# A change to a kernel

A Trainium2 kernel in Tile. Each change is traced through the code before it is run; then its result is given, and at the end why.

## The inputs

From the reference program:

~~~python
D_MODEL = 1024
BATCH = 1
SEQ = 1024
DEPTH = 1
DEC_BATCH = 1
DEC_SEQ = 256
PAST_LEN = 128
F32 = jnp.float32
N_MIXERS = 4
EXPAND = 2
E_WIDTH = EXPAND * D_MODEL
NORM_EPS = 1e-6
CHUNK = 64
HG_DK = 128
HG_HEADS = E_WIDTH // HG_DK
HG_DV = E_WIDTH // HG_HEADS
HY_EMB = 33
HY_BANDS = (HY_EMB - 1) // 2
HY_FH = 64
HY_INNER = 2
HY_SHORT = 3
HY_FAST_DECAY = 0.3
HY_SLOW_DECAY = 1.5
HY_TARGET = 1e-2
HY_FILTER_SCALE = 0.05
RT_HEADS = 4
RT_QK = D_MODEL
RT_DK = RT_QK // RT_HEADS
RT_DV = E_WIDTH // RT_HEADS
RT_ROPE_BASE = 10000.0
LRU_CONV = 4
LRU_BLOCKS = 16
LRU_BS = E_WIDTH // LRU_BLOCKS
LRU_C = 8.0
N_HG = len(range(0, DEPTH, N_MIXERS))
N_HY = len(range(1, DEPTH, N_MIXERS))
N_RT = len(range(2, DEPTH, N_MIXERS))
N_LRU = len(range(3, DEPTH, N_MIXERS))
kernel_name = 'hybrid_bidir_interleaved_encoder'
~~~

The reference program's inputs, by name, type and shape:

~~~text
x_prompt: float32 [1, 1024, 1024]
x_sample: float32 [1, 256, 1024]
c_prompt: float32 [1, 1024]
c_sample: float32 [1, 1024]
ada_w: float32 [1, 1024, 3072]
ada_b: float32 [1, 3072]
norm_g: float32 [1, 1024]
final_g: float32 [1024]
hg_lb: float32 [2, 2048]
hg_w_in: float32 [1, 1024, 10240]
hg_norm_g: float32 [1, 128]
hg_w_out: float32 [1, 2048, 1024]
hy_w_in: float32 [0, 1024, 8192]
hy_b_in: float32 [0, 8192]
hy_conv_w: float32 [0, 3, 6144]
hy_conv_b: float32 [0, 6144]
hy_f_w1: float32 [0, 33, 64]
hy_f_b1: float32 [0, 64]
hy_f_w2: float32 [0, 2, 64, 64]
hy_f_b2: float32 [0, 2, 64]
hy_f_wout: float32 [0, 64, 4096]
hy_f_freq: float32 [0, 64]
hy_skip: float32 [0, 2048]
hy_w_out: float32 [0, 2048, 1024]
rt_w_in: float32 [0, 1024, 6144]
rt_gn_g: float32 [0, 2048]
rt_w_out: float32 [0, 2048, 1024]
lru_w_in: float32 [0, 1024, 4096]
lru_conv_w: float32 [0, 4, 2048]
lru_conv_b: float32 [0, 2048]
lru_gate_w: float32 [0, 2, 2, 16, 128, 128]
lru_gate_b: float32 [0, 2, 2, 2048]
lru_lambda: float32 [0, 2, 2048]
lru_w_out: float32 [0, 2048, 1024]
~~~

## The kernel

This version passes the check below.

~~~python
import itertools
from contextlib import ExitStack
import concourse.bass as bass
import concourse.tile as tile
from concourse import bass_utils, mybir
from concourse.masks import make_identity
from concourse._compat import with_exitstack
F32 = mybir.dt.float32
F32R = mybir.dt.float32r
BF16 = mybir.dt.bfloat16
U32 = mybir.dt.uint32
AF = mybir.ActivationFunctionType
ALU = mybir.AluOpType
PE = mybir.EngineType.PE
PSUM = bass.MemoryType.PSUM
DRAM = bass.MemoryType.DRAM
P = 128
D = 1024
KT = D // P
E = 2048
NH = 16
TP = 1024
TS = 256
T = TP + TS
NT = T // P
C = 64
EPS = 1e-6
SEGS = ((0, 512), (512, 512), (1024, 256))
HP = 400
PACE = 1.25
PACE_LAST = 0.8
PACE_TAIL = 0.9
LEAD = 5
FIRST = (0, 8)
LAST = (7, 9)
@with_exitstack
def kernel_body(
    ctx: ExitStack,
    tc: tile.TileContext,
    x_prompt: bass.AP,
    x_sample: bass.AP,
    c_prompt: bass.AP,
    c_sample: bass.AP,
    ada_w: bass.AP,
    ada_b: bass.AP,
    norm_g: bass.AP,
    final_g: bass.AP,
    hg_lb: bass.AP,
    hg_w_in: bass.AP,
    hg_norm_g: bass.AP,
    hg_w_out: bass.AP,
    y_prompt: bass.AP,
    y_sample: bass.AP,
):
    nc = tc.nc
    pe, act, dve, pool, sp = nc.tensor, nc.scalar, nc.vector, nc.gpsimd, nc.sync
    w_in = hg_w_in[0].rearrange("(k p) n -> p k n", p=P)
    xs = [x_prompt[0, j * P:(j + 1) * P, :] for j in range(TP // P)] + \
         [x_sample[0, j * P:(j + 1) * P, :] for j in range(TS // P)]
    ys = [y_prompt[0, j * P:(j + 1) * P, :] for j in range(TP // P)] + \
         [y_sample[0, j * P:(j + 1) * P, :] for j in range(TS // P)]
    const = ctx.enter_context(tc.tile_pool(name="const", bufs=1))
    dram = ctx.enter_context(tc.tile_pool(name="dram", bufs=1, space=DRAM))
    ps = ctx.enter_context(tc.tile_pool(name="ps", bufs=1, space=PSUM))
    u_dram = dram.tile([P, NH - 1, T], F32, name="u_dram")
    u_last = dram.tile([P, 1, T], F32, name="u_last")
    gate_dram = dram.tile([2, D], F32, name="gate_dram")
    def pj_bank(name):
        return ps.tile([P, 512], F32, tag="pj", bufs=3, name=name)
    def tu_bank(name):
        return ps.tile([P, 512], F32, tag="tu", bufs=2, name=name)
    ident = const.tile([P, P], F32, name="ident")
    make_identity(nc, ident)
    eps_t = const.tile([P, 1], F32, name="eps_t")
    pool.memset(eps_t, EPS)
    ones_r = const.tile([P, P], F32R, name="ones_r")
    dve.memset(ones_r.bitcast(F32), 1.0 / P)
    lbT = const.tile([P, 2 * NH + 1], F32, name="lbT")
    f_scale = const.tile([P, NH], F32, name="f_scale")
    f_bias = const.tile([P, NH], F32, name="f_bias")
    k_bias = const.tile([P, NH], F32, name="k_bias")
    k_scale = const.tile([P, NH], F32, name="k_scale")
    ng_half = const.tile([P, 1], F32, name="ng_half")
    mod = const.tile([P, 2 * KT, 2], F32, name="mod")
    csT = const.tile([P, KT, 32], F32, name="csT")
    wp = tc.alloc_tile_pool(name="wp", bufs=1, side="right")
    hpool = tc.alloc_tile_pool(name="hpool", bufs=1, side="right")
    h_hi = [hpool.tile([P, KT, sl], F32R, name=f"h_hi{i}") for i, (_, sl) in enumerate(SEGS)]
    h_lo = [hpool.tile([P, KT, sl], F32R, name=f"h_lo{i}") for i, (_, sl) in enumerate(SEGS)]
    def load_w(src, name):
        raw = wp.tile([P, 1024], F32, tag="raw", bufs=2, name=f"{name}_r")
        a, b = src.shape[1], src.shape[2]
        sp.dma_start(raw.rearrange("p (a b) -> p a b", a=a), src)
        hi = wp.tile([P, 1024], F32R, tag="whi", bufs=3, name=f"{name}_h")
        lo = wp.tile([P, 1024], F32R, tag="wlo", bufs=3, name=f"{name}_l")
        act.copy(hi, raw)
        pool.tensor_tensor(lo, raw, hi.bitcast(F32), ALU.subtract)
        return (hi.rearrange("p (a b) -> p a b", a=a), lo.rearrange("p (a b) -> p a b", a=a))
    order = []
    for e in range(NH):
        order += [("q", e), ("ff", e)]
        if e % 2 == 0:
            order.append(("v", e))
        order += [("fb", e), ("z", e)]
    col = {"q": 0, "ff": E, "fb": 2 * E, "z": 4 * E}
    ready = {}
    def fetch(i):
        if i >= len(order):
            return
        kind, e = order[i]
        if kind == "v":
            ready[i] = [load_w(w_in[:, 4 * j:4 * j + 4, 3 * E + e * P:3 * E + (e + 2) * P],
                               f"wv{e}_{j}") for j in range(2)]
        else:
            c = col[kind] + e * P
            ready[i] = load_w(w_in[:, :, c:c + P], f"w{kind}{e}")
    p0 = tc.alloc_tile_pool(name="p0", bufs=1)
    crow = p0.tile([2, D], F32, name="crow")
    sp.dma_start(crow[0:1], c_prompt)
    sp.dma_start(crow[1:2], c_sample)
    aws = []
    for k in range(KT):
        aw = p0.tile([P, 2 * D], F32, tag="aw", bufs=4, name=f"aw{k}")
        sp.dma_start(aw, ada_w[0, k * P:(k + 1) * P, :2 * D])
        aws.append(aw)
        if k == 0:
            lbrow = p0.tile([2 * NH + 1, P], F32, name="lbrow")
            sp.dma_start(lbrow[:2 * NH], hg_lb.rearrange("l (h p) -> (l h) p", p=P))
            sp.dma_start(lbrow[2 * NH:], hg_norm_g)
            abn = p0.tile([24, P], F32, name="abn")
            sp.dma_start(abn[:16], ada_b[0, :2 * D].rearrange("(a p) -> a p", p=P))
            sp.dma_start(abn[16:], norm_g.rearrange("o (a p) -> (o a) p", p=P))
    pool.memset(csT, 0.0)
    cs_ps = tu_bank("cs_ps")
    for k in range(KT):
        pe.transpose(cs_ps[:, 2 * k:2 * k + 2], crow[:, k * P:(k + 1) * P], ident[:2, :2])
    act.activation(csT[:, :, 0:2], cs_ps[:, :2 * KT].rearrange("p (k c) -> p k c", c=2), AF.Silu)
    lb_ps = tu_bank("lb_ps")
    pe.transpose(lb_ps[:, :2 * NH + 1], lbrow, ident[:2 * NH + 1, :2 * NH + 1])
    pe.transpose(lb_ps[:, 64:88], abn, ident[:24, :24])
    dve.tensor_copy(lbT, lb_ps[:, :2 * NH + 1])
    abT = p0.tile([P, 24, 1], F32, name="abT")
    dve.tensor_copy(abT, lb_ps[:, 64:88].unsqueeze(2))
    mod_acc = pj_bank("mod_acc")
    for k in range(KT):
        for j in range(4):
            pe.matmul(mod_acc[32 * j:32 * j + 32, :], csT[:, k, :], aws[k][:, j * 512:(j + 1) * 512],
                      start=k == 0, stop=k == KT - 1)
    mrow = p0.tile([P, 512], F32, name="mrow")
    dve.tensor_copy(mrow, mod_acc)
    mod_ps = tu_bank("mod_ps")
    for c in range(4):
        pe.transpose(mod_ps[:, c * P:(c + 1) * P], mrow[:, c * P:(c + 1) * P], ident)
    mod4 = mod.rearrange("p (j c) r -> p c j r", c=4)
    dve.tensor_copy(mod4, mod_ps.rearrange("p (c j r) -> p c j r", c=4, r=32)[:, :, :, 0:2])
    dve.tensor_tensor(mod, mod, abT[:, :16].broadcast_to([P, 16, 2]), ALU.add)
    dve.tensor_scalar_add(mod[:, KT:], mod[:, KT:], 1.0)
    dve.tensor_tensor(mod[:, KT:], mod[:, KT:], abT[:, 16:].broadcast_to([P, KT, 2]), ALU.mult)
    xp_bank = itertools.cycle((("sc", 2), ("sc", 2), ("tu", 2), ("tu", 2), ("ob", 1)))
    def load_x(si):
        s0, sl = SEGS[si]
        grp = 0 if s0 < TP else 1
        xt = []
        for j in range(s0 // P, (s0 + sl) // P):
            xj = p0.tile([P, D], F32, tag="xj", bufs=7, name=f"xj{j}")
            sp.dma_start(xj, xs[j])
            sq = p0.tile([P, D], F32, tag="sq", bufs=1, name=f"sq{j}")
            ssum = p0.tile([P, 1], F32, tag="ssum", bufs=4, name=f"ssum{j}")
            act.activation(sq, xj, AF.Square, accum_out=ssum)
            rst = p0.tile([P, 1], F32, tag="rst", bufs=4, name=f"rst{j}")
            act.activation(rst, ssum, AF.Sqrt, bias=eps_t, scale=1.0 / D)
            dve.reciprocal(rst, rst)
            dve.tensor_scalar_mul(xj, xj, rst)
            xt.append(xj)
        for k in range(KT):
            tag, bufs = next(xp_bank)
            xp = ps.tile([P, 512], F32, tag=tag, bufs=bufs, name=f"xp{si}_{k}")
            for i, xj in enumerate(xt):
                pe.transpose(xp[:, i * P:(i + 1) * P], xj[:, k * P:(k + 1) * P], ident)
            hv = p0.tile([P, 512], F32, tag="hv", bufs=3, name=f"hv{si}_{k}")
            act.activation(hv[:, :sl], xp[:, :sl], AF.Identity,
                           bias=mod[:, k, grp:grp + 1], scale=mod[:, KT + k, grp:grp + 1])
            hi = h_hi[si][:, k, :]
            dve.tensor_copy(hi, hv[:, :sl])
            (dve if k % 2 else pool).tensor_tensor(h_lo[si][:, k, :], hv[:, :sl],
                                                   hi.bitcast(F32), ALU.subtract)
    for si in range(3):
        load_x(si)
        if si < 2:
            fetch(si)
    def gate_rows():
        aws, acc = {}, []
        def load(k):
            aws[k] = wp.tile([P, 1024], F32, tag="raw", bufs=2, name=f"awg{k}")
            sp.dma_start(aws[k], ada_w[0, k * P:(k + 1) * P, 2 * D:])
        def step(k):
            if k == 0:
                acc.append(pj_bank("gacc"))
            for j in range(4):
                pe.matmul(acc[0][32 * j:32 * j + 32, :256], csT[:, k, :], aws[k][:, j * 256:(j + 1) * 256],
                          start=k == 0, stop=k == KT - 1)
            if k < KT - 1:
                load(k + 1)
                return
            grow = pp.tile([P, 512], F32, tag="kt", bufs=2, name="grow")
            gb_ = grow[:, 256:]
            dve.memset(gb_, 0.0)
            for j in range(4):
                for c in range(2):
                    sp.dma_start(gb_[32 * j + c:32 * j + c + 1],
                                 ada_b[:, 2 * D + j * 256:2 * D + (j + 1) * 256])
            dve.tensor_tensor(grow[:, :256], gb_, acc[0][:, :256], ALU.add)
            for j in range(4):
                sp.dma_start(gate_dram[:, j * 256:(j + 1) * 256], grow[32 * j:32 * j + 2, :256])
        load(0)
        return [lambda k=k: step(k) for k in range(KT)]
    e0 = p0.tile([P, NH], F32, name="e0")
    e1 = p0.tile([P, NH], F32, name="e1")
    mx = p0.tile([P, NH], F32, name="mx")
    dve.tensor_tensor(mx, lbT[:, :NH], lbT[:, NH:2 * NH], ALU.max)
    dve.tensor_tensor(e0, lbT[:, :NH], mx, ALU.subtract)
    dve.tensor_tensor(e1, lbT[:, NH:2 * NH], mx, ALU.subtract)
    act.activation(e0, e0, AF.Exp)
    act.activation(e1, e1, AF.Exp)
    dve.tensor_tensor(e1, e1, e0, ALU.add)
    dve.reciprocal(e1, e1)
    dve.tensor_tensor(e0, e0, e1, ALU.mult)
    dve.tensor_scalar(f_scale, e0, -0.5, 0.5, ALU.mult, ALU.add)
    dve.tensor_tensor(f_bias, e0, f_scale, ALU.add)
    dve.tensor_scalar_mul(k_bias, f_scale, 0.5)
    dve.tensor_scalar_mul(k_scale, f_scale, -0.5)
    dve.tensor_scalar_mul(ng_half, lbT[:, 2 * NH:2 * NH + 1], 0.5)
    p0.release()
    pp = tc.alloc_tile_pool(name="pp", bufs=1)
    reset = pp.tile([P, 512], BF16, name="reset")
    pool.memset(reset, 1.0)
    pool.memset(reset.rearrange("p (n c) -> p n c", c=C)[:, :, 0:1], 0.0)
    m_fw = pp.tile([P, P], F32, name="m_fw")
    m_bw = pp.tile([P, P], F32, name="m_bw")
    pool.memset(m_fw, 1.0)
    pool.memset(m_bw, 1.0)
    pool.affine_select(m_fw, m_fw, pattern=[[1, P]], compare_op=ALU.is_ge, fill=0.0,
                       base=0, channel_multiplier=-1)
    pool.affine_select(m_bw, m_bw, pattern=[[-1, P]], compare_op=ALU.is_ge, fill=0.0,
                       base=0, channel_multiplier=1)
    a_bw = pp.tile([P, 4, P], F32, name="a_bw")
    pool.memset(a_bw, 0.0)
    def t4(tag, bufs, name, si, dt=F32):
        w = SEGS[si][1]
        return pp.tile([P, w], dt, tag=f"{tag}_{w}", bufs=bufs[0] if w == 512 else bufs[1], name=name)
    def chunks(t):
        return t.rearrange("p (n c) -> p n c", c=C)
    def halves(t):
        return t.rearrange("p (n a c) -> p n a c", a=2, c=C)
    v_t, g_t, k_t, q_t, z_t = {}, {}, {}, {}, {}
    f_t, dec_t, a_t, s_t = {}, {}, {}, {}
    def evac_gate(d):
        def f(e, si, acc):
            g = t4("g", (6, 3), f"g{e}_{d}_{si}", si)
            ins = act.activation(g, acc, AF.Tanh, scale=0.5)
            k = t4("k", (3, 2), f"k{e}_{d}_{si}", si)
            pool.tensor_scalar(k, g, k_scale[:, e:e + 1], k_bias[:, e:e + 1], ALU.mult, ALU.add)
            g_t[e, d, si], k_t[e, d, si] = g, k
            return ins
        return f
    def evac_silu(tag, dst):
        def f(e, si, acc):
            t = t4(tag, (3, 1) if tag == "q" else (2, 1), f"{tag}{e}_{si}", si)
            ins = act.activation(t, acc, AF.Tanh, scale=0.5)
            dve.scalar_tensor_tensor(t, t, 1.0, acc, ALU.add, ALU.mult)
            dst[e, si] = t
            return ins
        return f
    evac = {"q": evac_silu("q", q_t), "z": evac_silu("z", z_t), "ff": evac_gate(0), "fb": evac_gate(1)}
    seg_order = {"q": (0, 1, 2), "z": (1, 0, 2), "ff": (0, 1, 2), "fb": (1, 0, 2)}
    def project(kind, e, w, segs):
        hi, lo = w
        for si in segs:
            s0, sl = SEGS[si]
            acc = pj_bank(f"p{kind}{e}_{si}")
            n = 0
            for k in range(KT):
                for a, h in ((hi, h_hi), (hi, h_lo), (lo, h_hi)):
                    pe.matmul(acc[:, :sl], a[:, k, :], h[si][:, k, :],
                              start=n == 0, stop=n == 3 * KT - 1)
                    n += 1
                if k == KT - 1:
                    with tc.high_priority(offset=HP):
                        last = evac[kind](e, si, acc[:, :sl])
                yield 0.65 * sl / 512
        if kind in ("ff", "fb") and (len(segs) == 3 or segs == (2,)):
            with tc.issue_after(last.ins):
                gates(e, 0 if kind == "ff" else 1)
    def project_v(e, w):
        for t in range(NT):
            acc = pj_bank(f"pv{e}_{t}")
            si = min(t // 4, 2)
            c = slice(t * P - SEGS[si][0], (t + 1) * P - SEGS[si][0])
            n = 0
            for k in range(KT):
                hi, lo = w[k // 4]
                for h, a in ((h_hi, hi), (h_hi, lo), (h_lo, hi)):
                    pe.matmul(acc[:, :2 * P], h[si][:, k, c], a[:, k % 4, :],
                              start=n == 0, stop=n == 3 * KT - 1)
                    n += 1
                if k == KT - 1:
                    with tc.high_priority(offset=HP):
                        v = pp.tile([P, 2 * P], F32, tag="v", bufs=11, name=f"vt{e}_{t}")
                        dve.tensor_copy(v, acc[:, :2 * P])
                        v_t[e, t] = v[:, :P]
                        v_t[e + 1, t] = v[:, P:]
                yield 0.33
    def gates(e, d):
        for si in seg_order["ff" if d == 0 else "fb"]:
            g = g_t[e, d, si]
            act.activation(g, g, AF.Ln, bias=f_bias[:, e:e + 1], scale=f_scale[:, e:e + 1])
        mid, last = (32, 63) if d == 0 else (31, 0)
        ca, cb = (0, 1) if d == 0 else (1, 0)
        for si in seg_order["ff" if d == 0 else "fb"]:
            s0, sl = SEGS[si]
            nb, nch = sl // P, sl // C
            g, k, q = g_t[e, d, si], k_t.pop((e, d, si)), q_t[e, si]
            gs = g if d == 0 else g[:, ::-1]
            dve.tensor_tensor_scan(gs, reset[:, :sl], gs, 0.0, ALU.mult, ALU.add)
            qe = t4("qe", (2, 2), f"qe{e}_{d}_{si}", si)
            ke = t4("ke", (2, 2), f"ke{e}_{d}_{si}", si)
            ku = t4("ku", (2, 2), f"ku{e}_{d}_{si}", si)
            xx = t4("xx", (2, 2), f"xx{e}_{d}_{si}", si)
            g3 = chunks(g)
            dve.tensor_tensor(chunks(qe), g3, g3[:, :, mid:mid + 1].broadcast_to([P, nch, C]), ALU.subtract)
            dve.tensor_tensor(chunks(ku), g3[:, :, last:last + 1].broadcast_to([P, nch, C]), g3, ALU.subtract)
            act.activation(ke, qe, AF.Exp, scale=-1.0)
            act.activation(qe, qe, AF.Exp)
            act.activation(ku, ku, AF.Exp)
            act.activation(g, g, AF.Exp)
            g4, q4, k4, u4, x4 = (halves(t) for t in (g, q, k, ku, xx))
            dec = pp.tile([P, nb, 2, 1], F32, tag="dec", bufs=4, name=f"dec{e}_{d}_{si}")
            dve.tensor_copy(dec, g4[:, :, :, last:last + 1])
            ds_ = pp.tile([P, nb], F32, tag="decs", bufs=8, name=f"decs{e}_{d}_{si}")
            dve.tensor_tensor(ds_, dec[:, :, 0, 0], dec[:, :, 1, 0], ALU.mult)
            dec_t[e, d, si] = ds_
            dve.tensor_tensor(ke, ke, k, ALU.mult)
            dve.tensor_tensor(qe, qe, q, ALU.mult)
            dve.tensor_tensor(x4[:, :, ca], u4[:, :, ca], k4[:, :, ca], ALU.mult)
            dve.tensor_tensor(u4[:, :, cb], u4[:, :, cb], k4[:, :, cb], ALU.mult)
            dve.tensor_tensor(u4[:, :, ca], x4[:, :, ca], dec[:, :, cb].broadcast_to([P, nb, C]), ALU.mult)
            dve.tensor_tensor(x4[:, :, cb], g4[:, :, cb], q4[:, :, cb], ALU.mult)
            dve.tensor_tensor(g4[:, :, ca], g4[:, :, ca], q4[:, :, ca], ALU.mult)
            dve.tensor_tensor(g4[:, :, cb], x4[:, :, cb], dec[:, :, ca].broadcast_to([P, nb, C]), ALU.mult)
            f_t[e, d, si] = (qe, ke, ku, x4)
    def attention(e):
        kts = {}
        def used(d, si):
            b0 = SEGS[si][0] // P
            return [(b, b - b0) for b in range(b0, b0 + SEGS[si][1] // P) if b not in (LAST, FIRST)[d]]
        def keys(d, si):
            ku = f_t[e, d, si][2]
            bl = used(d, si)
            tp = tu_bank(f"kt{e}_{d}_{si}")
            for b, i in bl:
                c = slice(i * P, (i + 1) * P)
                pe.transpose(tp[:, c], ku[:, c], ident)
            kt = pp.tile([P, 512], F32, tag="kt", bufs=2, name=f"kts{e}_{d}_{si}")
            c = slice(bl[0][1] * P, (bl[-1][1] + 1) * P)
            dve.tensor_copy(kt[:, c], tp[:, c])
            kts[d, si] = kt
        def states(d, si):
            kt = kts[d, si]
            bl = used(d, si)
            up = tu_bank(f"up{e}_{d}_{si}")
            for b, i in bl if d == 0 else bl[::-1]:
                c = slice(i * P, (i + 1) * P)
                pe.matmul(up[:, c], kt[:, c], v_t[e, b], start=True, stop=True)
            for b, i in bl if d == 0 else bl[::-1]:
                c = slice(i * P, (i + 1) * P)
                s = pp.tile([P, P], F32, tag=f"s{d}", bufs=8, name=f"s{e}_{d}_{b}")
                if b in (FIRST, LAST)[d]:
                    dve.tensor_copy(s, up[:, c])
                else:
                    dve.scalar_tensor_tensor(s, s_t[d, b], dec_t[e, d, si][:, i:i + 1], up[:, c],
                                             ALU.mult, ALU.add)
                s_t[d, b + (1, -1)[d]] = s
        def scores(d, si):
            qe, ke, _, x4 = f_t[e, d, si]
            nb = SEGS[si][1] // P
            ca, cb = (0, 1) if d == 0 else (1, 0)
            sps = ps.tile([P, 4, P], F32, tag="sc", bufs=2, name=f"sc{e}_{d}_{si}")
            for i in range(nb):
                for c in range(2):
                    o = i * P + c * C
                    pe.matmul(sps[c * C:(c + 1) * C, i, c * C:(c + 1) * C],
                              ke[:, o:o + C], qe[:, o:o + C], start=True, stop=True)
                pe.matmul(sps[ca * C:(ca + 1) * C, i, cb * C:(cb + 1) * C],
                          x4[:, i, ca], x4[:, i, cb], start=True, stop=True)
            mshape = [P, nb, P]
            if d == 0:
                dve.memset(sps[32:64, :nb, 0:32], 0.0)
                dve.memset(sps[64:128, :nb, 0:64], 0.0)
                dve.memset(sps[96:128, :nb, 64:96], 0.0)
                a_t[si] = t4("aa", (2, 1), f"aa{e}_{si}", si)
                pool.memset(a_t[si], 0.0)
                dve.copy_predicated(a_t[si].rearrange("p (n c) -> p n c", c=P),
                                    m_fw.bitcast(U32).unsqueeze(1).broadcast_to(mshape), sps[:, :nb])
            else:
                dve.memset(sps[0:32, :nb, 32:64], 0.0)
                dve.memset(sps[0:64, :nb, 64:128], 0.0)
                dve.memset(sps[64:96, :nb, 96:128], 0.0)
                dve.copy_predicated(a_bw[:, :nb], m_bw.bitcast(U32).unsqueeze(1).broadcast_to(mshape),
                                    sps[:, :nb])
                pool.tensor_tensor(a_t[si].rearrange("p (n c) -> p n c", c=P),
                                   a_t[si].rearrange("p (n c) -> p n c", c=P), a_bw[:, :nb], ALU.add)
        obs, mss = {}, {}
        def out(b):
            si = min(b // 4, 2)
            s0, sl = SEGS[si]
            i = b - s0 // P
            if i == 0:
                obs[si] = ps.tile([P, 512], F32, tag="ob", bufs=1, name=f"ob{e}_{si}")
            ob = obs[si]
            c = slice(i * P, (i + 1) * P)
            ops = [(v_t[e, b], a_t[si][:, c])]
            if b not in FIRST:
                ops.append((s_t[0, b], g_t[e, 0, si][:, c]))
            if b not in LAST:
                ops.append((s_t[1, b], g_t[e, 1, si][:, c]))
            for n, (l, r) in enumerate(ops):
                pe.matmul(ob[:, c], l, r, start=n == 0, stop=n == len(ops) - 1)
            if (i + 1) * P == sl:
                sq = t4("qe", (2, 2), f"sq{e}_{si}", si)
                act.activation(sq, ob[:, :sl], AF.Square)
                sh = t4("ku", (2, 2), f"sh{e}_{si}", si, F32R)
                slo = t4("ke", (2, 2), f"sl{e}_{si}", si, F32R)
                dve.tensor_copy(sh, sq)
                dve.tensor_tensor(slo, sq, sh.bitcast(F32), ALU.subtract)
                u = t4("xx", (2, 2), f"u{e}_{si}", si)
                dve.scalar_tensor_tensor(u, ob[:, :sl], ng_half, z_t[e, si], ALU.mult, ALU.mult)
                mss[si] = (sh, slo, u, sq)
        def norm(si):
            s0, sl = SEGS[si]
            sh, slo, u, rs = mss[si]
            ms = tu_bank(f"ms{e}_{si}")
            pe.matmul(ms[:, :sl], ones_r, sh, start=True, stop=False)
            pe.matmul(ms[:, :sl], ones_r, slo, start=False, stop=True)
            act.activation(rs, ms[:, :sl], AF.Ln, bias=eps_t)
            act.activation(rs, rs, AF.Exp, scale=-0.5)
            dve.tensor_tensor(u, u, rs, ALU.mult)
            dst = u_dram[:, e, s0:s0 + sl] if e < NH - 1 else u_last[:, 0, s0:s0 + sl]
            sp.dma_start(dst, u)
        return [lambda f=f, a=a: f(*a) for f, a in (
            (keys, (0, 0)), (scores, (0, 0)), (keys, (0, 1)), (scores, (0, 1)), (states, (0, 0)),
            (keys, (0, 2)), (states, (0, 1)), (scores, (0, 2)), (states, (0, 2)),
            (keys, (1, 1)), (scores, (1, 1)), (keys, (1, 0)), (states, (1, 1)), (scores, (1, 0)),
            (out, (4,)), (out, (5,)), (out, (6,)), (out, (7,)), (keys, (1, 2)), (states, (1, 0)),
            (scores, (1, 2)), (out, (0,)), (norm, (1,)), (out, (1,)), (out, (2,)), (out, (3,)),
            (states, (1, 2)), (out, (8,)), (norm, (0,)), (out, (9,)))], lambda: norm(2)
    def piece(todo):
        with tc.high_priority(offset=HP):
            todo.pop(0)()
    HALF = NH // 2
    wo_h, wo_l, ub, y_acc = {}, {}, {}, {}
    def load_wo(pl, e):
        wo_h[e] = pl.tile([P, D], F32R, name=f"wo_h{e}")
        wo_l[e] = pl.tile([P, D], F32R, name=f"wo_l{e}")
        raw = pa.tile([P, D], F32, tag="wraw", bufs=2, name=f"wo{e}_r")
        sp.dma_start(raw, hg_w_out[0, e * P:(e + 1) * P, :])
        act.copy(wo_h[e], raw)
        (pool if e % 3 == 2 else dve).tensor_tensor(wo_l[e], raw, wo_h[e].bitcast(F32), ALU.subtract)
    def load_u(j, half):
        pl, bufs = (pb, 2) if half else (pa, 3)
        ur = pa.tile([P, HALF, P], F32, tag="ur", bufs=3, name=f"ur{j}_{half}")
        uh = pl.tile([P, HALF, P], F32R, tag="uh", bufs=bufs, name=f"uh{j}_{half}")
        ul = pl.tile([P, HALF, P], F32R, tag="ul", bufs=bufs, name=f"ul{j}_{half}")
        c = slice(j * P, (j + 1) * P)
        if half:
            sp.dma_start(ur[:, :HALF - 1], u_dram[:, HALF:, c])
            sp.dma_start(ur[:, HALF - 1:], u_last[:, :, c])
        else:
            sp.dma_start(ur, u_dram[:, :HALF, c])
        act.copy(uh, ur)
        dve.tensor_tensor(ul, ur, uh.bitcast(F32), ALU.subtract)
        ub[j, half] = (uh, ul)
    y_tags = ("pj", "pj", "pj", "sc", "sc", "ob", "tu", "tu")
    y_bufs = {"pj": 3, "tu": 2, "sc": 2, "ob": 1}
    def y_bank(j, n):
        if (j, n) not in y_acc:
            tag = y_tags[(2 * j + n) % 8]
            y_acc[j, n] = ps.tile([P, 512], F32, tag=tag, bufs=y_bufs[tag], name=f"y{j}_{n}")
        return y_acc[j, n]
    def y_mm(j, ns, e):
        uh, ul = ub[j, e // HALF]
        for u, w, first, last in ((uh, wo_h, True, False), (uh, wo_l, False, False), (ul, wo_h, False, True)):
            for n in ns:
                pe.matmul(y_bank(j, n), u[:, e % HALF, :], w[e][:, n * 512:(n + 1) * 512],
                          start=first and e == 0, stop=last and e == NH - 1)
    def y_ahead():
        for e in range(HALF):
            for j, n in ((0, 0), (0, 1), (1, 0)):
                y_mm(j, (n,), e)
                yield 0.65
    with tc.manual_schedule(engines={PE}):
        todo, held, extra = [], None, []
        credit, credit2 = 0.0, 0.0
        for i, (kind, e) in enumerate(order):
            if i == 0:
                continue
            w = ready.pop(i)
            if i == 1:
                wq = ready.pop(0)
                gen = itertools.chain(*[project(kd, 0, ww, (si,)) for si in range(3)
                                        for kd, ww in (("q", wq), ("ff", w))])
            elif kind == "v":
                gen = project_v(e, w)
            else:
                gen = project(kind, e, w, seg_order[kind])
            fetch(i + 1)
            if (kind, e) == ("q", 1):
                extra = gate_rows()
            pace = PACE_LAST if e == NH - 1 else PACE
            for dt in gen:
                credit += dt
                credit2 += dt
                if todo and credit >= pace:
                    piece(todo)
                    credit = 0.0
                if extra and credit2 >= 4.0:
                    extra.pop(0)()
                    credit2 = 0.0
            if kind == "fb":
                while todo:
                    piece(todo)
                todo, late = attention(e)
                if held:
                    todo.insert(3, held)
                held = late
                credit = 0.0
        hpool.release()
        wp.release()
        pa = tc.alloc_tile_pool(name="pa", bufs=1, side="right", reuse_waits="tile")
        load_u(0, 0)
        load_wo(pa, 0)
        load_wo(pa, 1)
        load_u(1, 0)
        for e in range(2, HALF):
            load_wo(pa, e)
        load_u(2, 0)
        todo.append(held)
        for _ in range(LEAD):
            piece(todo)
        credit = 0.0
        for dt in y_ahead():
            credit += dt
            if todo and credit >= PACE_TAIL:
                piece(todo)
                credit = 0.0
        while todo:
            piece(todo)
        pp.release()
        pb = tc.alloc_tile_pool(name="pb", bufs=1, reuse_waits="tile")
        for e in range(HALF, NH):
            load_wo(pb, e)
        load_u(0, 1)
        load_u(1, 1)
        fg = pb.tile([P, D], F32, name="fg")
        sp.dma_start(fg, final_g.partition_broadcast(P))
        gb = pb.tile([P, D], F32, name="gb")
        for e in range(HALF):
            y_mm(1, (1,), e)
        for e in range(HALF):
            y_mm(2, (0, 1), e)
        for j in range(NT):
            if j in FIRST:
                sp.dma_start(gb, gate_dram[FIRST.index(j), :].partition_broadcast(P))
            xj = pa.tile([P, D], F32, tag="wraw", bufs=2, name=f"xj2_{j}")
            sp.dma_start(xj, xs[j])
            if j + 3 < NT:
                load_u(j + 3, 0)
            if j < NT - 1:
                for e in range(HALF if j < 3 else 0, NH):
                    y_mm(j, (0, 1), e)
            else:
                for n in range(2):
                    for e in range(NH):
                        y_mm(j, (n,), e)
            if j + 2 < NT:
                load_u(j + 2, 1)
            yt = pb.tile([P, D], F32, tag="yt", bufs=1, name=f"yt{j}")
            ssum = pb.tile([P, 2], F32, tag="ssum2", bufs=2, name=f"ssum2_{j}")
            for n in range(2):
                c = slice(n * 512, (n + 1) * 512)
                dve.tensor_tensor(yt[:, c], y_bank(j, n), gb[:, c], ALU.mult)
                dve.tensor_tensor(yt[:, c], yt[:, c], xj[:, c], ALU.add)
                act.activation(y_bank(j, n), yt[:, c], AF.Square, accum_out=ssum[:, n:n + 1])
            rst = pb.tile([P, 1], F32, tag="rst2", bufs=2, name=f"rst2_{j}")
            dve.tensor_tensor(rst, ssum[:, 0:1], ssum[:, 1:2], ALU.add)
            act.activation(rst, rst, AF.Sqrt, bias=eps_t, scale=1.0 / D)
            dve.reciprocal(rst, rst)
            for n in range(2):
                c = slice(n * 512, (n + 1) * 512)
                dve.scalar_tensor_tensor(yt[:, c], yt[:, c], rst, fg[:, c], ALU.mult, ALU.mult)
                sp.dma_start(ys[j][:, c], yt[:, c])
        pb.release()
        pa.release()
_INS = ['x_prompt', 'x_sample', 'c_prompt', 'c_sample', 'ada_w', 'ada_b', 'norm_g', 'final_g',
        'hg_lb', 'hg_w_in', 'hg_norm_g', 'hg_w_out']
_OUTS = [((1, TP, D), 'float32'), ((1, TS, D), 'float32')]
def kernel(**inputs):
    import numpy as _np
    import concourse.bacc as _bacc
    import concourse.tile as _tile
    from concourse import mybir as _mybir
    from concourse.bass_utils import run_bass_kernel_spmd as _run
    nc = _bacc.Bacc("TRN2", target_bir_lowering=False, num_devices=1)
    arrays, args = {}, []
    for name in _INS:
        a = _np.ascontiguousarray(inputs[name])
        arrays[f"in_{name}_dram"] = a
        args.append(nc.dram_tensor(f"in_{name}_dram", a.shape, _mybir.dt.from_np(a.dtype), kind="ExternalInput").ap())
    for i, (shape, dtype) in enumerate(_OUTS):
        dt = _mybir.dt.from_np(_np.dtype(dtype))
        args.append(nc.dram_tensor(f"out_{i}_dram", shape, dt, kind="ExternalOutput").ap())
    with _tile.TileContext(nc) as tc:
        kernel_body(tc, *args)
    r = _run(nc, [arrays], core_ids=[0])
    return tuple(r.results[0][f"out_{i}_dram"] for i in range(len(_OUTS)))
~~~

## The check

Each version is built for the chip and then run in the instruction-level simulator with its race detector on. The run must end, and the outputs must be finite and agree with the reference within bounds. A version can fail by a data race, a semaphore race, a deadlock, NaN or inf, wrong values, a read of memory that it has not written, or a refusal by the build. The simulator fills memory that was never written with NaN and refuses most reads of bytes that still belong to an earlier tile. Tile gives a tile its slot at its first write; tiles of one tag take their slots in the order in which the code first writes them, while other ready work may be reordered; a deadlock over slots is found when the kernel is built.

## Change 1, to the kernel above

~~~diff
--- before.py
+++ after.py
@@ -27,7 +27,9 @@
 EPS = 1e-6
 SEGS = ((0, 512), (512, 512), (1024, 256))
 HP = 400
-PACE = 1.25
+LAG = (2.0, 8.0)
+PACE = (1.25, 1.25)
+LAG_LAST = 3.0
 PACE_LAST = 0.8
 PACE_TAIL = 0.9
 LEAD = 5
@@ -343,10 +345,10 @@
             dve.tensor_tensor(qe, qe, q, ALU.mult)
             dve.tensor_tensor(x4[:, :, ca], u4[:, :, ca], k4[:, :, ca], ALU.mult)
             dve.tensor_tensor(u4[:, :, cb], u4[:, :, cb], k4[:, :, cb], ALU.mult)
-            dve.tensor_tensor(u4[:, :, ca], x4[:, :, ca], dec[:, :, cb].broadcast_to([P, nb, C]), ALU.mult)
+            pool.tensor_tensor(u4[:, :, ca], x4[:, :, ca], dec[:, :, cb].broadcast_to([P, nb, C]), ALU.mult)
             dve.tensor_tensor(x4[:, :, cb], g4[:, :, cb], q4[:, :, cb], ALU.mult)
             dve.tensor_tensor(g4[:, :, ca], g4[:, :, ca], q4[:, :, ca], ALU.mult)
-            dve.tensor_tensor(g4[:, :, cb], x4[:, :, cb], dec[:, :, ca].broadcast_to([P, nb, C]), ALU.mult)
+            pool.tensor_tensor(g4[:, :, cb], x4[:, :, cb], dec[:, :, ca].broadcast_to([P, nb, C]), ALU.mult)
             f_t[e, d, si] = (qe, ke, ku, x4)
     def attention(e):
         kts = {}
@@ -453,6 +455,8 @@
             (out, (4,)), (out, (5,)), (out, (6,)), (out, (7,)), (keys, (1, 2)), (states, (1, 0)),
             (scores, (1, 2)), (out, (0,)), (norm, (1,)), (out, (1,)), (out, (2,)), (out, (3,)),
             (states, (1, 2)), (out, (8,)), (norm, (0,)), (out, (9,)))], lambda: norm(2)
+    def pace_of(e):
+        return PACE_LAST if e == NH - 1 else PACE[e % 2]
     def piece(todo):
         with tc.high_priority(offset=HP):
             todo.pop(0)()
@@ -499,7 +503,7 @@
                 yield 0.65
     with tc.manual_schedule(engines={PE}):
         todo, held, extra = [], None, []
-        credit, credit2 = 0.0, 0.0
+        credit, credit2, owner = 0.0, 0.0, 0
         for i, (kind, e) in enumerate(order):
             if i == 0:
                 continue
@@ -515,7 +519,7 @@
             fetch(i + 1)
             if (kind, e) == ("q", 1):
                 extra = gate_rows()
-            pace = PACE_LAST if e == NH - 1 else PACE
+            pace = pace_of(owner)
             for dt in gen:
                 credit += dt
                 credit2 += dt
@@ -532,7 +536,8 @@
                 if held:
                     todo.insert(3, held)
                 held = late
-                credit = 0.0
+                owner = e
+                credit = pace_of(e) - (LAG_LAST if e == NH - 1 else LAG[e % 2])
         hpool.release()
         wp.release()
         pa = tc.alloc_tile_pool(name="pa", bufs=1, side="right", reuse_waits="tile")
~~~

### Trace

1. The diff, hunk by hunk.
   - Constants: `LAG = (2.0, 8.0)`, `PACE = (1.25, 1.25)` and `LAG_LAST = 3.0`. Only Python floats.
   - `gates`: two multiplies move from `dve` to `pool`. They write `u4[:, :, ca]` (tag `ku`) and `g4[:, :, cb]` (tag `g`), and read `x4` (tag `xx`) and `dec`.
   - `pace_of(e)` is added. It returns `PACE_LAST` for e = 15, else 1.25.
   - `owner` is initialised to 0, and `pace` follows `owner` instead of the current `e`.
   - After each `fb`, `credit` is set to `pace_of(e) - LAG[e % 2]` (or `LAG_LAST`) instead of 0. This moves attention pieces later in PE program order relative to the projections and `gates`, so it touches every rotating tag written by both: `qe`, `ke`, `ku`, `xx`, `v`, `kt`, `tu`, `ob`.

2. The Pool multiplies. The operands `u4`, `x4`, `g4` and `dec` are all F32 tiles of `pp`, which is SBUF. The Trainium skill's PSUM page says that GpSimd cannot access PSUM, and no operand here is in PSUM. Output and first-input shapes are [P, nb, C], and `dec[:, :, cb].broadcast_to([P, nb, C])` is the same expression as before.

3. Ordering around the moved multiplies. After the Pool op reads `x4[:, :, ca]`, the next DVE op writes `x4[:, :, cb]`, which is a different half. The last Pool op reads `x4[:, :, cb]`, written by DVE. These are cross-engine dependencies on pool tiles, and Tile generates those semaphores. Readers in `keys` and `out` are tracked the same way. No race is found here.

4. Names. `PACE` is now a tuple. Its uses are `PACE[e % 2]` in `pace_of`; the scalar use `PACE_LAST if e == NH - 1 else PACE` was replaced. `owner` is set before the loop. No type error remains.

5. Units of work. `project` over three segments yields 8 × 0.65, 8 × 0.65 and 8 × 0.325 (256/512 × 0.65), which is 13.0. Between the end of `fb e` and the end of `ff e+1` the order holds `z e`, `q e+1`, `ff e+1`: 39 units. `v` comes after `ff`, so it does not help before that point.

6. Piece numbering. `attention(e)` returns 30 pieces. From e = 1 on, `todo.insert(3, held)` makes 31. With `held` counted, `out(7)` is piece 19, `norm(1)` is 24, `out(1)` 25, `out(2)` 26, `out(3)` 27 and `norm(0)` 30.

7. Count in the unchanged code, credit 0, pace 1.25. Two steps of 0.65 give 1.3 and fire one piece; four steps of 0.325 give 1.3 and fire one piece. Each 13-unit projection fires 8 + 2 = 10. By the end of `ff e+1`, 30 pieces have fired, so `out(3)` (27) precedes `gates(e+1, 0)`.

8. Count for even owners after the change. Credit starts at 1.25 − 2.0 = −0.75. Three steps give 1.2, below 1.25; the fourth fires piece 1. The remaining 12 steps of 0.65 fire 6 and the small segment fires 2, so `z` gives 9. Then 10 + 10 make 29, still past 27.

9. Count for odd owners, first e = 1. Credit starts at 1.25 − 8.0 = −6.75.
   - `z1`: 12 steps reach 1.05; the 13th fires piece 1; steps 14 and 15 fire piece 2; step 16 leaves 0.65. Two small steps reach 1.3 and fire piece 3; four more fire piece 4; two leave 0.65.
   - `q2`: the first step fires piece 5; the next 14 fire 6 to 12; one leaves 0.65; two small steps fire 13; four fire 14; two leave 0.65.
   - `ff2`: the same pattern fires 15 to 24.

   When the generator resumes after its last yield and calls `gates(2, 0)`, only 24 pieces are written. The last is `norm(1)` of e = 1; `out(1)`, `out(2)` and `out(3)` are still in `todo`.

10. Does that order matter for a tag? `out(3)` completes segment 0 ((i + 1) * P = 512) and writes `sq = t4("qe", (2, 2), ...)`, plus `sh` in `ku`, `slo` in `ke` and `u` in `xx`. Each 512-wide tag has two slots, shared with `gates`. Code order of the first writes of `qe_512` is now:
   - `gates(1, 1)`: segment 1 in slot A, segment 0 in slot B;
   - `sq1_1` (from `out(7)`): slot A after `scores(1, 1)`;
   - `gates(2, 0)` segment 0: slot B after `scores(1, 0)`;
   - `gates(2, 0)` segment 1: slot A after `norm(1)` finishes with `rs`;
   - `sq1_0` from `out(3)`: needs A or B again.

   Slots go in code order, so the high priority of a piece does not let `sq1_0` overtake the two tiles of `gates(2, 0)`.

11. Who frees A or B for `sq1_0`? Both hold head 2's `qe`, whose readers include `pe.matmul(..., ke[:, o:o + C], qe[:, o:o + C], ...)` in `scores(0, 0)` and `scores(0, 1)` of `attention(2)`. That list is created only after `fb 2`, following `while todo: piece(todo)`, which first writes every remaining piece of head 1. PE is under `tc.manual_schedule(engines={PE})`, so it follows that written order.

12. Following the wait. Head 1's `norm(0)` issues `pe.matmul(ms[:, :sl], ones_r, sh, ...)`. It waits for `sh`, which waits for `sq1_0`, which waits for a `qe_512` slot, which waits for `scores` of head 2 on PE, which stands behind that `norm(0)` in PE order. The cycle closes. Nothing outside it frees a slot, because `qe_512` has exactly two.

13. Could another tag break the cycle? `ku_512`, `ke_512` and `xx_512` show the same sequence and the same two slots, so they repeat the wait rather than remove it. The 256-wide tags do not: `gates(2, 0)` takes the slot freed by `scores(0, 2)`, and `sq1_2` takes the one freed by `scores(1, 2)`, both earlier head-1 pieces.

14. The `v` tag, briefly. At the start of `project_v(2)`, head 1 has issued `out` for blocks 4 to 7 and 0, so five slots plus the spare eleventh are available, with more during `v` and `fb`. A stall there looks temporary; the fault of step 12 does not depend on it.

15. Weighing. The Pool moves are legal and ordered by Tile. The lag of 8.0 for odd heads places the first writes of `gates(2, 0)` before those of head 1's segment-0 `out(3)`, and two slots per tag cannot serve that order with PE fixed. The cycle is set by written order alone, not by timing, and it is met at e = 1, when the kernel is built. The forecast is a slot deadlock.

Verdict before the run: it deadlocks (chance of passing: 4 in 100).

### Result

The version deadlocked.

~~~text
DeadlockException: Deadlock detected!
Tile aa2_2_3281 (needed by I-3282, InstMemset from kernel.py::403) is waiting for a slot of tag 'aa_256' of pool 'pp' (bufs=1); all of that tag's slots are held by aa1_2_2266.
Tile aa3_0_3946 (needed by I-3947, InstMemset from kernel.py::403) is waiting for a slot of tag 'aa_512' of pool 'pp' (bufs=2); all of that tag's slots are held by aa2_0_3144, aa2_1_3198.
Tile ob1_2_2702 (needed by I-2703, InstMatmult from kernel.py::429) is waiting for a slot of tag 'ob' of pool 'ps' (bufs=1); all of that tag's slots are held by ob1_0_2510.
Tile wz2_h_2933 (needed by I-2935, InstTensorCopy from kernel.py::98) is waiting for a slot of tag 'whi' of pool 'wp' (bufs=3); all of that tag's slots are held by wfb2_h_2616, wv2_0_h_2371, wv2_1_h_2377.
Tile wff3_r_3284 (needed by I-3285, InstDMACopy from kernel.py::95) is waiting for a slot of tag 'raw' of pool 'wp' (bufs=2); all of that tag's slots are held by wq3_r_3096, wz2_r_2931.
Tile sq1_0_2663 (needed by I-2664, InstActivation from kernel.py::432) is waiting for a slot of tag 'qe_512' of pool 'pp' (bufs=2); all of that tag's slots are held by qe2_0_0_2546, qe2_0_1_2569.
If the tiles on a line above must be live at the same time, raise bufs= for their tag or give some of them another tag.
  line 626, in kernel: with _tile.TileContext(nc) as tc:
~~~

## Trying a fix

Steps 9 to 12 hold. The line with `sq1_0_2663`, from `out(3)`, is their case: both slots of `qe_512` (bufs=2) are held by `qe2_0_0_2546` and `qe2_0_1_2569`, written first by `gates(2, 0)` after 24 pieces. `LAG` at 8.0 set it off; piece 27 must come before.

~~~diff
--- before.py
+++ after.py
@@ -28,5 +28,5 @@
 SEGS = ((0, 512), (512, 512), (1024, 256))
 HP = 400
-LAG = (2.0, 8.0)
+LAG = (2.0, 4.0)
 PACE = (1.25, 1.25)
 LAG_LAST = 3.0
~~~

Odd heads start at 1.25 - 4.0 = -2.75. Step 7 of `z` fires piece 1, so `z` fires 7 pieces, and `q` and `ff` fire 10 each: 27, so `out(3)` is written before `gates(e+1, 0)`. Nothing is spare in that count. `project_v` still needs `out(8)`, piece 29, for its tenth `v` tile; it is written during `v`. Even heads keep 29. The Pool multiplies stay and could hide a second fault, which looks unlikely. Chance of passing: 88 in 100.

The patched version passed the check.

The pass confirms that a written order with `out(3)` ahead of `gates(e+1, 0)` builds and runs; it does not settle the best lag, and the patched version was not run on a chip. It cures the fault, since the two slots are again requested in an order that PE can serve. It gives up half of the odd-head lag of 8.0 and keeps the Pool multiplies, `owner` and the other lags. The count leaves no piece to spare.

## Why change 1 failed

Slots of a tag go in code order, a rule given by the check, and PE follows its written order under `tc.manual_schedule(engines={PE})`. So an evacuation of head e that PE work of head e still needs must be written before tiles that take both slots of its tag and that only PE work of head e + 1 can release. One such tile in a two-slot tag leaves a slot that earlier PE work can free, as step 13 finds for the 256-wide tags. Before change 1, credit 0 protected these lines: 30 pieces were written before `gates(2, 0)`.

On a chip. The build stops while the instructions are being ordered, so no program exists and nothing reaches a chip.

The trace in hindsight. The forecast of a slot deadlock was right, and steps 9 to 12 decided it. The counts in steps 5 to 9 recompute.

Step 1 is false in one detail: "every rotating tag written by both: `qe`, `ke`, `ku`, `xx`, `v`, `kt`, `tu`, `ob`". Only the first four are written by attention pieces and by projections or `gates`. In that part of the code `v` belongs to `project_v`, `tu` and `ob` belong to attention, and `kt` is shared with `gate_rows`.

Step 12 is sound but names `norm(0)`, piece 30. PE is already stopped at `out(8)`, piece 29, whose `ob` bank is held at least until the waiting `sq1_0` is written from it.

The patched version puts the 27th piece in the small segment of `ff`, just before `gates(e+1, 0)`. A later change to `PACE`, `LAG` or the list of pieces needs the count of step 9 again.

To carry over. When a change delays interleaved pieces, count how many are written before the next producer of a shared tag, and check whether that producer's tiles fill the tag's slots and can be released only by instructions placed after the delayed pieces in a fixed engine order.
